# A change to a kernel

A Trainium2 kernel in raw Bass. Each change is traced through the code before it is run; then its result is given, and at the end why.

## The inputs

From the reference program:

~~~python
D_MODEL = 1024
BATCH = 1
SEQ = 1024
DEPTH = 1
PLE_DIM = 256
D_POOL = D_MODEL // 2
POOL_WINDOWS = (2, 4, 8, 16)
N_POOL_GROUPS = len(POOL_WINDOWS)
POOL_GROUP_DIM = D_POOL // N_POOL_GROUPS
SB_HEADS = 8
SB_HEAD_DIM = 64
D_SB = SB_HEADS * SB_HEAD_DIM
Q_BLOCK = 128
D_FF = ((8 * D_MODEL // 3 + 255) // 256) * 256
D_IN = D_POOL + 3 * D_SB + 2 * D_MODEL
RMS_EPS = 1e-6
A_HEADS = 8
A_HEAD_DIM = 64
A_WIDTH = A_HEADS * A_HEAD_DIM
DECAY_LORA = 64
ICLR_LORA = 64
DECAY_SCALE = 0.6065306597
GN_EPS = 64e-5
B_HEADS = 8
QK_NOPE_DIM = 64
QK_ROPE_DIM = 32
V_HEAD_DIM = 64
Q_LORA_RANK = 256
KV_LORA_RANK = 128
B_WIDTH = B_HEADS * V_HEAD_DIM
ROPE_THETA = 10000.0
NORM_EPS = 1e-6
N_BRANCHES = 2
SHIFT_COLS = 3 * A_WIDTH + DECAY_LORA + ICLR_LORA
IN_COLS = SHIFT_COLS + A_WIDTH + Q_LORA_RANK + KV_LORA_RANK + QK_ROPE_DIM + B_WIDTH + N_BRANCHES * D_MODEL
_drawn_inputs = setup_inputs
def setup_inputs(seed=0):
    out = dict(first_inputs(seed))
    for name, value in second_inputs(seed + 1).items():
        if name != "x":
            out[name + "_2"] = value
    return out
def setup_inputs(seed=0):
    import zlib
    import numpy as np
    out = dict(_drawn_inputs(seed))
    spreads = {}
    factors = {'pool_scale': 3.754,
     'norm_ple': 8.0,
     'b_gate_2': 8.0,
     'k_k_2': 48.2,
     'gn_bias_2': 57.728,
     'g_q_2': 8.0,
     'g_kv_2': 7.702,
     'w0_2': 3.371,
     'w_decay_up_2': 6.325,
     'w_iclr_up_2': 2.88,
     'k_a_2': 8.0,
     'gn_gain_2': 8.0}
    for name, (base, spread) in spreads.items():
        noise = np.random.default_rng([zlib.crc32(name.encode()), seed]).standard_normal(out[name].shape)
        drawn = base * np.exp(spread * noise) if base else spread * noise
        out[name] = __import__('jax').numpy.asarray(drawn.astype(out[name].dtype))
    for name, factor in factors.items():
        out[name] = (out[name] * factor).astype(out[name].dtype)
    return out
~~~

## The kernel

This version passes the check below. Parts that the changes do not touch are left out, as marked.

~~~python
from contextlib import ExitStack
import numpy as np
import concourse.bass as bass
from concourse import mybir
F32 = mybir.dt.float32
F32R = mybir.dt.float32r
I32 = mybir.dt.int32
ACT = mybir.ActivationFunctionType
ALU = mybir.AluOpType
AX = mybir.AxisListType
P = 128
D = 1024
S = 1024
# ... lines 14 to 20 stand in the diff
PAIRS = 4
HD = 64
FF = 2816
FF_TILES = FF // P
FF_CHUNKS = (8, 8, 6)
assert sum(FF_CHUNKS) == FF_TILES
GN_EPS = 64e-5
DECAY = 0.6065306597
CH = 64
NC = HALF // CH
LEVELS = 5
ROPE = 32
ROPE_THETA = 10000.0
MLA_SCALE = (HD + ROPE) ** -0.5
ROUND = 1.5 * 2.0 ** 23
TWO_PI = (6.28125, 1.93500518798828125e-3, 3.0199159819e-07)
PI_BELOW = 3.1415925
CONST = {}
_at = 0
for _name, _width in (("ident", P), ("mean", P), ("headsum", P),
                      ("sb_mask", P), ("mla_mask", P), ("pair_ident", HD), ("strict_t", HD), ("strict", HD),
                      ("incl_t", HD), ("lev0", HD), ("lev0_t", HD), ("lev1", HD), ("lev2", HD), ("lev3", HD),
                      ("lev4", HD), ("lev5", HD), ("rope_sum", P), ("pool_count", 64), ("reset", HALF),
                      ("rope", 8)):
    CONST[_name] = (_at, _at + _width)
    _at += _width
N_CONST = _at
VEC = {}
_at = 0
for _name, _width in (("norm_mix", 8), ("norm_ffn", 8), ("norm_ple", 8), ("norm_final", 8), ("pool_scale", 4),
                      ("g_pre", 8), ("g_post", 8), ("b_gate", 16), ("mu", 13), ("w0", 4), ("a0", 4), ("k_k", 4),
                      ("k_a", 4), ("r_k", 4), ("gn_gain", 4), ("gn_bias", 4), ("g_q", 2), ("g_kv", 1)):
    VEC[_name] = _at
    _at += _width
N_VEC = _at
BLK = {"pool": 0}
TILE = {"pool": 0}
def _stage(name, after, blocks, tiles):
    BLK[name] = BLK[after] + blocks
    TILE[name] = TILE[after] + tiles
_stage("sb", "pool", 4, 4)
_stage("merge", "sb", 16, 16)
_stage("out", "merge", 24, 32)
_stage("ffn", "out", 8, 8)
_stage("ple", "ffn", 2 * FF_TILES + KT * len(FF_CHUNKS), 2 * FF_TILES + KT * len(FF_CHUNKS))
_stage("mla", "ple", 16, 16)
_stage("rwkv", "mla", 4 + 2 * 4, 4 + 5 * 4)
_stage("merge2", "rwkv", 2 + 4 * 8, 2 + 10 * 4)
_stage("out2", "merge2", 8, 16)
_stage("end", "out2", 8, 8)
class Core:
    def __init__(self, nc, ctx):
        self.nc, self.ctx, self.sems = nc, ctx, {}
        self.ahead, self.half = {}, {}
    def sem(self, name):
        if name not in self.sems:
            self.sems[name] = self.ctx.enter_context(self.nc.semaphore(name))
        return self.sems[name]
    def at(self, name, offset, shape, dt=F32):
        return self.nc.alloc_sbuf_tensor_at(name, [P, *shape], dt, offset=offset)
def layout(nc, ctx):
    k = Core(nc, ctx)
    kb = 1024
    W = 16512
    K = W + 24 * kb
    H = K + 10 * kb
# ... lines 87 to 92 left out
    k.const = k.at("const", K, [N_CONST])
    k.vec = k.at("vec", V + 12 * kb, [N_VEC])
    k.one = k.at("one", V + 12 * kb + 4 * N_VEC, [1])
    k.h_hi = k.at("h_hi", H, [KT, S], F32R)
    k.h_lo = k.at("h_lo", H + 32 * kb, [KT, S], F32R)
    k.x = k.at("x_res", X, [KT, S])
    k.inv = k.at("inv", V, [S])
    k.tmp0 = k.at("tmp0", V + 4 * kb, [S])
    k.tmp1 = k.at("tmp1", V + 8 * kb, [S])
    k.tmp = [k.tmp0, k.tmp1]
    k.sq = [k.tmp0, k.tmp1]
    k.sq_ple = [k.at(f"sq_ple{n}", C + (24 + 4 * n) * kb, [S]) for n in range(2)]
    k.sumsq = k.at("sumsq", C + 56 * kb, [S])
    k.std = k.at("std", C + 60 * kb, [S])
    k.u_pad = k.at("u_pad", X, [16 + S])
    k.win = [k.at(f"win{n}", X + (n + 1) * 4160, [16 + S]) for n in range(2)]
    k.pooled = k.at("pooled", X + 3 * 4160, [S])
    k.ya_hi = k.at("ya_hi", C, [4, S], F32R)
    k.ya_lo = k.at("ya_lo", C + 16 * kb, [4, S], F32R)
    k.yb_hi = k.at("yb_hi", C + 32 * kb, [4, S], F32R)
    k.yb_lo = k.at("yb_lo", C + 48 * kb, [4, S], F32R)
    k.sb_q = [k.at(f"sb_q{h}", X + 4 * h * kb, [S]) for h in range(2)]
    k.sb_k = k.at("sb_k", X + 8 * kb, [S])
    k.sb_v = k.at("sb_v", X + 12 * kb, [KT, P])
    k.sb_a = k.at("sb_a", X + 16 * kb, [2, S])
    k.sb_f = k.at("sb_f", X + 24 * kb, [2, S])
    k.sb_vt = k.at("sb_vt", V + 4 * kb, [S])
    k.sb_o = k.at("sb_o", V + 4 * kb, [KT, P])
    k.sb_at = k.at("sb_at", V + 8 * kb, [2, HALF])
    k.merged = k.at("merged", X, [KT, S])
    k.x_again = k.at("x_again", C, [KT, S])
    k.hid_hi = k.at("hid_hi", C, [SUB, S], F32R)
    k.hid_lo = k.at("hid_lo", C + 32 * kb, [SUB, S], F32R)
    k.p_raw = k.at("p_raw", C + 16 * kb, [2, S])
    k.p_hi = k.at("p_hi", C, [2, S], F32R)
    k.p_lo = k.at("p_lo", C + 8 * kb, [2, S], F32R)
    k.cq_hi = k.at("cq_hi", X, [2, S], F32R)
    k.cq_lo = k.at("cq_lo", X + 8 * kb, [2, S], F32R)
    k.ckv_hi = k.at("ckv_hi", X + 16 * kb, [1, S], F32R)
    k.ckv_lo = k.at("ckv_lo", X + 20 * kb, [1, S], F32R)
    k.trig = k.at("trig", X + 24 * kb, [S])
    k.inv_q = k.at("inv_q", X + 28 * kb, [S])
    k.inv_kv = k.at("inv_kv", C, [S])
    k.mla_k = k.at("mla_k", C + 4 * kb, [S])
    k.mla_q = k.at("mla_q", C + 8 * kb, [S])
    k.mla_v = k.at("mla_v", C + 12 * kb, [2, KT, HD])
    k.mla_p = k.at("mla_p", C + 16 * kb, [2, S])
    k.mla_o = k.at("mla_o", C + 24 * kb, [KT, P])
    k.mla_gate = k.at("mla_gate", C + 28 * kb, [S])
    k.mla_vt = k.at("mla_vt", V + 4 * kb, [S])
    k.mla_out = k.at("mla_out", C + 32 * kb, [4, S])
    k.mla_pt = k.at("mla_pt", V + 8 * kb, [2, HALF])
    k.latent = k.at("latent", C + 32 * kb, [3, S])
    k.latent_sq = k.at("latent_sq", C + 44 * kb, [3, S])
    k.latent_std = k.at("latent_std", C + 56 * kb, [2, S])
    k.pos = k.at("pos", V + 4 * kb, [S], I32)
    k.angle = k.at("angle", V + 8 * kb, [S])
    k.turns = k.at("turns", X + 16 * kb, [S])
    k.pe_raw = k.at("pe_raw", X + 20 * kb, [S])
# ... lines 152 to 157 stand in the diff
    at = X + 3 * 4128
    k.rw_z = k.at("rw_z", at, [S])
    k.rw_sg = k.at("rw_sg", at + 4 * kb, [S])
    k.rw_b = k.at("rw_b", at + 8 * kb, [S])
    k.rw_kk = k.at("rw_kk", at + 12 * kb, [S])
    k.rw_centred = k.at("rw_centred", at + 16 * kb, [HALF])
    k.rw_s = k.at("rw_s", at + 18 * kb, [HD])
    k.rw_pc = k.at("rw_pc", at + 18 * kb + 256, [S // CH])
    assert at + 18 * kb + 320 <= C
    k.rw_up = k.at("rw_up", K + 4 * N_CONST + 32, [P])
    k.rw_d = k.at("rw_d", V + 4 * kb, [S])
    k.rw_e = k.at("rw_e", V + 8 * kb, [S])
    k.rw_t = [k.at(f"rw_t{n}", V + (4 + 2 * n) * kb, [HALF]) for n in range(3)]
    k.gate_out = k.at("gate_out", V + 4 * kb, [S])
    k.rw_rstd = k.at("rw_rstd", V + 10 * kb, [HALF])
    k.rw_l = k.at("rw_l", C, [S])
    k.rw_wdad = k.at("rw_wdad", C + 4 * kb, [S])
    k.rw_out = k.at("rw_out", C + 8 * kb, [2, HALF])
    at = C + 12 * kb
    for name in ("rp", "kkp", "bq", "kq", "be", "ke", "rkv"):
        k.ahead[name] = [k.at(f"rw_{name}{g}", at + 2 * g * kb, [NC, HD]) for g in range(2)]
        at += 4 * kb
    for name in ("lt", "akt", "xm", "xt", "t1", "arbt", "arkt", "kkp_tm", "v_tm", "be_tm", "ke_tm", "akv"):
        k.half[name] = k.at(f"rw_{name}", at, [NC, HD])
        at += 2 * kb
    assert at <= V
    for name, room in (("w1_t", "lt"), ("u0", "xm"), ("u", "t1"), ("s", "akt"), ("y", "akv")):
        k.half[name] = k.half[room]
    k.back = [k.at(f"back{n}", at, [S]) for n, at in enumerate([X + 4 * n * kb for n in (0, 1, 2, 5, 6)] + [C, C + 4 * kb])]
    k.yb2_hi, k.yb2_lo, k.ya2_hi, k.ya2_lo = (k.at(name, H + 16 * n * kb, [PAIRS, S], F32R)
                                              for n, name in enumerate(("yb2_hi", "yb2_lo", "ya2_hi", "ya2_lo")))
    k.x1_again = k.at("x1_again", C, [KT, S])
    k.dps = nc.alloc_psum_tensor("dps", [P, 2, S], F32)
    k.aps = nc.alloc_psum_tensor("aps", [P, 4, HALF], F32)
    return k
def const(k, name, lo=0, hi=P):
    a, b = CONST[name]
    return k.const[lo:hi, a:b]
def vec(k, name, n):
    return k.vec[:, bass.ds(n + VEC[name], 1)] if not isinstance(n, int) else k.vec[:, VEC[name] + n:VEC[name] + n + 1]
def one(t, n):
    return t[:, n, :] if isinstance(n, int) else t[:, bass.ds(n, 1), :].rearrange("p a t -> p (a t)")
def dense(k, pe, blk, slot, sub, rhs_hi, rhs_lo, n_k, pair, use, done, rows=P, ready=None,
          first=True, last=True):
    pe.wait_ge(k.sem("w_split"), blk + 1)
    if first:
        pe.wait_ge(k.sem(f"pair{pair}_out"), use + 1)
    for t in range(n_k):
        if ready is not None:
            pe.wait_ge(k.sem(ready[0]), ready[1] + t + 1)
        for n, (w, x) in enumerate(((k.w_hi, rhs_hi), (k.w_hi, rhs_lo), (k.w_lo, rhs_hi))):
            for h in range(2):
                mm = k.nc.tensor.matmul(k.dps[0:rows, pair, h * HALF:(h + 1) * HALF], w[:, slot, sub + t, 0:rows],
                                        x(t)[:, h * HALF:(h + 1) * HALF],
                                        start=first and t == 0 and n == 0, stop=last and t == n_k - 1 and n == 2)
    if done is not None:
        mm.then_inc(k.sem(done), 1)
def dense_part(k, pe, blk, slot, pair, use, done, lo, hi):
    if lo == 0:
        pe.wait_ge(k.sem("w_split"), blk + 1)
        pe.wait_ge(k.sem(f"pair{pair}_out"), use + 1)
    for n in range(lo, hi):
        t, h = n // 6, n % 2
        w, x = ((k.w_hi, k.h_hi), (k.w_hi, k.h_lo), (k.w_lo, k.h_hi))[n % 6 // 2]
        mm = k.nc.tensor.matmul(k.dps[:, pair, h * HALF:(h + 1) * HALF], w[:, slot, t, :], x[:, t, h * HALF:(h + 1) * HALF],
                                start=n < 2, stop=n >= 6 * KT - 2, skip_group_check=True)
    if hi == 6 * KT:
        mm.then_inc(k.sem(done), 1)
def stat(k, pe, norm):
    pe.wait_ge(k.sem("sumsq_done"), KT * (norm + 1) + 2)
    for h in range(2):
        mm = k.nc.tensor.matmul(k.aps[:, h, :], const(k, "mean"), k.sumsq[:, h * HALF:(h + 1) * HALF],
                                start=True, stop=True)
    mm.then_inc(k.sem("stat_done"), 1)
def fixed_wait(k, act):
    act.wait_ge(k.sem("vec_loaded"), 16)
def split_act(k, act, n, gain=None, src=None):
    src = k.x if src is None else src
    scale = 1.0 if gain is None else vec(k, gain, n)
    if not isinstance(n, int):
        fixed_wait(k, act)
    k.nc.scalar.activation(one(k.h_hi, n), one(src, n), ACT.Copy, scale=scale).then_inc(k.sem("h_hi_done"), 1)
def split_dve(k, dve, fill, n, gain=None, src=None):
    src = k.x if src is None else src
    dve.wait_ge(k.sem("h_hi_done"), n + (KT * fill + 1))
    if gain is None:
        ins = k.nc.vector.tensor_tensor(one(k.h_lo, n), one(src, n), one(k.h_hi, n).bitcast(F32), ALU.subtract)
    else:
        ins = k.nc.vector.scalar_tensor_tensor(one(k.h_lo, n), one(src, n), vec(k, gain, n),
                                               one(k.h_hi, n).bitcast(F32), ALU.mult, ALU.subtract)
    ins.then_inc(k.sem("h_lo_done"), 1)
def square_wait(k, act, norm, n):
    act.wait_ge(k.sem("sumsq_done"), n + (KT * norm + 1))
def square_act(k, act, norm, n, sq, waited=False):
    if not waited:
        square_wait(k, act, norm, n)
    if not isinstance(n, int) and not waited:
        fixed_wait(k, act)
    k.nc.scalar.activation(sq, one(k.x, n), ACT.Square).then_inc(k.sem("sq_done"), 1)
def sumsq_begin(k, dve, norm):
    if norm:
        dve.wait_ge(k.sem("stat_done"), norm)
    k.nc.vector.memset(k.sumsq[:, :], 0.0).then_inc(k.sem("sumsq_zero"), 1)
    dve.wait_ge(k.sem("sumsq_zero"), norm + 1)
def sumsq_dve(k, dve, norm, n, sq):
    dve.wait_ge(k.sem("sumsq_done"), n + (KT * norm + 2))
    dve.wait_ge(k.sem("sq_done"), n + (KT * norm + 1))
    k.nc.vector.tensor_tensor(k.sumsq[:, :], k.sumsq[:, :], sq, ALU.add).then_inc(k.sem("sumsq_done"), 1)
def inv_act(k, act, norm):
    act.wait_ge(k.sem("stat_done"), norm + 1)
    k.nc.scalar.activation(k.std[:, :], k.aps[:, 0:2, :].rearrange("p a b -> p (a b)"), ACT.Sqrt,
                           bias=EPS).then_inc(k.sem("std_done"), 1)
def inv_dve(k, dve, norm):
    dve.wait_ge(k.sem("std_done"), norm + 1)
    k.nc.vector.reciprocal(k.inv[:, :], k.std[:, :]).then_inc(k.sem("inv_done"), 1)
    dve.wait_ge(k.sem("inv_done"), norm + 1)
def rows(x):
    return lambda t: x[:, t, :]
def entry_act(k, act, x_t):
    for q in range(4):
        act.dma_start(k.x[:, 2 * q:2 * q + 2, :], x_t[:, 2 * q:2 * q + 2, :]).then_inc(k.sem(f"x_loaded{q}"), 16)
    act.wait_ge(k.sem("vec_loaded"), 16)
    for n in range(KT):
        if n % 2 == 0:
            act.wait_ge(k.sem(f"x_loaded{n // 2}"), 16)
# ... lines 283 to 288 stand in the diff
    for n in range(KT):
        split_dve(k, dve, 0, n, "norm_mix")
        sumsq_dve(k, dve, 0, n, k.sq[n % 2][:, :])
    inv_dve(k, dve, 0)
def pool_pe(k, pe):
    for g in range(POOL_GROUPS):
        dense(k, pe, BLK["pool"] + g, g % 2, 0, rows(k.h_hi), rows(k.h_lo), KT, g % 2, g // 2, "blk_done",
              ready=("h_lo_done", 0) if g == 0 else None)
        if g == 0:
            pe.wait_ge(k.sem("const_loaded"), 16)
            stat(k, pe, 0)
def pool_dve(k, dve):
    v = k.nc.vector
    dve.wait_ge(k.sem("const_loaded"), 16)
    v.memset(k.u_pad[:, 0:16], 0.0).then_inc(k.sem("u_zero"), 1)
    sums = 0
    for g, w in enumerate(WINDOWS):
        dve.wait_ge(k.sem("blk_done"), BLK["pool"] + g + 1)
        if g == 0:
            dve.wait_ge(k.sem("inv_done"), 1)
            dve.wait_ge(k.sem("u_zero"), 1)
        v.tensor_tensor(k.u_pad[:, 16:], k.dps[:, g % 2, :], k.inv[:, :], ALU.mult).then_inc(k.sem(f"pair{g % 2}_out"), 1)
        dve.wait_ge(k.sem(f"pair{g % 2}_out"), g // 2 + 2)
        src, reach, step = k.u_pad, 1, 1
        while step < w:
            dst = k.win[0] if src is not k.win[0] else k.win[1]
            v.tensor_tensor(dst[:, reach:], src[:, reach:], src[:, reach - step:16 + S - step],
                            ALU.add).then_inc(k.sem("win_done"), 1)
            sums += 1
            dve.wait_ge(k.sem("win_done"), sums)
            src, step = dst, 2 * step
            reach += step
        if g:
            dve.wait_ge(k.sem("pool_hi_done"), g)
        a = CONST["pool_count"][0] + 16 * g
        v.tensor_tensor(k.pooled[:, 0:16], src[:, 16:32], k.const[:, a:a + 16], ALU.mult).then_inc(k.sem("head_done"), 1)
        v.scalar_tensor_tensor(k.pooled[:, 16:], src[:, 32:], 1.0 / w, k.u_pad[:, 32:], ALU.mult,
                               ALU.subtract).then_inc(k.sem("body_done"), 1)
        dve.wait_ge(k.sem("head_done"), g + 1)
        v.tensor_tensor(k.pooled[:, 0:16], k.pooled[:, 0:16], k.u_pad[:, 16:32], ALU.subtract).then_inc(k.sem("pooled_done"), 1)
        dve.wait_ge(k.sem("pool_hi_done"), g + 1)
        v.tensor_tensor(k.ya_lo[:, g, :], k.pooled[:, :], k.ya_hi[:, g, :].bitcast(F32),
                        ALU.subtract).then_inc(k.sem("pool_lo_done"), 1)
def pool_act(k, act):
    for g in range(POOL_GROUPS):
        act.wait_ge(k.sem("body_done"), g + 1)
        act.wait_ge(k.sem("pooled_done"), g + 1)
        k.nc.scalar.activation(k.ya_hi[:, g, :], k.pooled[:, :], ACT.Copy).then_inc(k.sem("pool_hi_done"), 1)
UNITS = [(0, b) for b in range(KT)] + [(1, b) for b in range(KT - 1, -1, -1)]
N_UNITS = len(UNITS)
TURNS = [(u, first, min(4, b + 1 - first)) for u, (h, b) in enumerate(UNITS) for first in range(0, b + 1, 4)]
N_TURNS = len(TURNS)
UNIT_END = [max(g for g, t in enumerate(TURNS) if t[0] == u) for u in range(N_UNITS)]
HEAD_END = [max(g for g, t in enumerate(TURNS) if UNITS[t[0]][0] == h) for h in range(2)]
def unit_turns(u):
    return [g for g, t in enumerate(TURNS) if t[0] == u]
def sb_z(k, u):
    return k.aps[:, 2 * (u % 2):2 * (u % 2) + 2, :].rearrange("p a b -> p (a b)")
def sb_turned(k, g):
    return k.dps[:, 1 - g % 2, 0:HALF]
def sb_sums(k, h):
    return k.dps[:, 1 - h, HALF:]
# ... lines 351 to 356 stand in the diff
        dense(k, pe, blk + 1, 1, 0, rows(k.h_hi), rows(k.h_lo), KT, 1, use, "blk_done")
        dense(k, pe, blk + 2, 0, 0, rows(k.h_hi), rows(k.h_lo), KT, 0, use + 1, "blk_done")
        def scores(u):
            h, b = UNITS[u]
            if u >= 2:
                pe.wait_ge(k.sem("sb_beta_done"), i * N_UNITS + (u - 1))
            for lo in range(0, (b + 1) * P, HALF):
# ... lines 364 to 370 stand in the diff
            pe.wait_ge(k.sem("sb_a_done"), i * N_UNITS + (u + 1))
            if g >= 2:
                pe.wait_ge(k.sem("sb_at_done"), i * N_TURNS + (g - 1))
            for t in range(n):
                mm = k.nc.tensor.transpose(sb_turned(k, g)[:, t * P:(t + 1) * P], k.sb_a[:, u % 2, (first + t) * P:(first + t + 1) * P], ident)
            mm.then_inc(k.sem("sb_t_done"), 1)
        def values(g):
            u, first, n = TURNS[g]
            h, b = UNITS[u]
            pe.wait_ge(k.sem("sb_at_done"), i * N_TURNS + (g + 1))
            for t in range(n):
                mm = mul(sb_sums(k, h)[:, b * HD:(b + 1) * HD], k.sb_at[:, g % 2, t * P:(t + 1) * P],
                         k.sb_v[:, first + t, h * HD:(h + 1) * HD], start=g in (0, HEAD_END[0] + 1) and t == 0,
                         stop=first + t == b, skip_group_check=True)
            mm.then_inc(k.sem("sb_pv_done"), 1)
        pe.wait_ge(k.sem("pair0_out"), use + 2)
        pe.wait_ge(k.sem("pair1_out"), use + 2)
        pe.wait_ge(k.sem("sb_y_done"), i + 1)
        scores(0)
        pe.wait_ge(k.sem("pair0_out"), use + 3)
        for b in range(KT):
            mm = k.nc.tensor.transpose(k.aps[:, 2 + b // 4, (b % 4) * P:(b % 4 + 1) * P], k.sb_vt[:, b * P:(b + 1) * P], ident)
        mm.then_inc(k.sem("sb_vtr_done"), 1)
        pe.wait_ge(k.sem("sb_v_done"), i + 1)
        scores(1)
        for s in range(2, N_UNITS + 2):
            if s < N_UNITS:
                scores(s)
            for g in unit_turns(s - 2):
                turn(g)
                if g:
                    values(g - 1)
        values(N_TURNS - 1)
        pe.wait_ge(k.sem("pool_lo_done"), POOL_GROUPS)
        pe.wait_ge(k.sem("sb_o_done"), i * 2 + 1)
        dense(k, pe, blk + 3, 1, 0, lambda t: one(k.ya_hi, i), lambda t: one(k.ya_lo, i), 1, 1, use + 1, "blk_done")
        pe.wait_ge(k.sem("sb_o_done"), i * 2 + 2)
        for b in range(KT):
            mm = k.nc.tensor.transpose(k.aps[:, b // 4, b % 4 * P:(b % 4 + 1) * P], k.sb_o[:, b, :], ident)
        mm.then_inc(k.sem("sb_ot_done"), 1)
def sb_dve(k, dve):
    v = k.nc.vector
    v.memset(k.zero[:, :], 0.0)
    v.memset(k.sb_q[0][HD:P, :], 0.0)
    v.memset(k.sb_q[1][0:HD, :], 0.0).then_inc(k.sem("sb_pad_done"), 1)
    dve.wait_ge(k.sem("sb_pad_done"), 1)
    dve.sem_inc(k.sem("sb_y_done"), 1)
    with dve.Fori(0, PAIRS) as i:
        blk, use = i * 4 + BLK["sb"], i * 2 + TILE["sb"] // 2
        dve.wait_ge(k.sem("blk_done"), blk + 1)
        for h, head in enumerate(HEADS):
            ins = v.scalar_tensor_tensor(k.sb_q[h][head, :], k.dps[head, 0, :], HD ** -0.5, k.inv[head, :], ALU.mult, ALU.mult)
        ins.then_inc(k.sem("pair0_out"), 1)
        dve.wait_ge(k.sem("blk_done"), blk + 2)
        v.tensor_tensor(k.sb_k[:, :], k.dps[:, 1, :], k.inv[:, :], ALU.mult).then_inc(k.sem("pair1_out"), 1)
        dve.wait_ge(k.sem("blk_done"), blk + 3)
        v.tensor_tensor(k.sb_vt[:, :], k.dps[:, 0, :], k.inv[:, :], ALU.mult).then_inc(k.sem("pair0_out"), 1)
        for u in range(N_UNITS):
            w = (UNITS[u][1] + 1) * P
# ... lines 430 to 441 left out
        v.tensor_tensor(one(k.yb_lo, i), k.aps[:, 0:2, :].rearrange("p a b -> p (a b)"), one(k.yb_hi, i).bitcast(F32),
                        ALU.subtract).then_inc(k.sem("sb_y_done"), 1)
def sb_act(k, act):
    a = k.nc.scalar
    def copy(i, g):
# ... lines 447 to 450 left out
        a.activation(k.sb_at[:, g % 2, 0:n * P], sb_turned(k, g)[:, 0:n * P], ACT.Copy).then_inc(k.sem("sb_at_done"), 1)
    def take(i, h):
        act.wait_ge(k.sem("sb_pv_done"), i * N_TURNS + (HEAD_END[h] + 1))
        a.activation(k.sb_o[:, :, h * HD:(h + 1) * HD], sb_sums(k, h).rearrange("p (a b) -> p a b", a=KT), ACT.Copy).then_inc(k.sem("sb_o_done"), 1)
    with act.Fori(0, PAIRS) as i:
        act.wait_ge(k.sem("sb_vtr_done"), i + 1)
        for s in range(N_UNITS + 2):
            if s < N_UNITS:
                z, w = sb_z(k, s), (UNITS[s][1] + 1) * P
# ... lines 460 to 463 left out
            if s == 0:
                a.activation(k.sb_v[:, :, :].rearrange("p a b -> p (a b)"), k.aps[:, 2:4, :].rearrange("p a b -> p (a b)"),
                             ACT.Copy).then_inc(k.sem("sb_v_done"), 1)
# ... lines 467 to 478 left out
        a.activation(one(k.ya_hi, i), k.dps[:, 1, :], ACT.Copy, scale=vec(k, "pool_scale", i)).then_inc(k.sem("sb_ya_hi_done"), 1)
        act.wait_ge(k.sem("sb_ot_done"), i + 1)
        fixed_wait(k, act)
        a.activation(one(k.yb_hi, i), k.aps[:, 0:2, :].rearrange("p a b -> p (a b)"), ACT.Copy).then_inc(k.sem("sb_yb_hi_done"), 1)
# ... lines 483 to 569 left out
    before, blk, tile = 0, BLK["ffn"], TILE["ffn"]
    for c, n in enumerate(FF_CHUNKS):
        yield c, n, before, blk, tile, blk + 2 * n, tile + 2 * n
        before, blk, tile = before + n, blk + 2 * n + KT, tile + 2 * n + KT
def ffn_pe(k, pe):
    for c, n_f, before, blk, tile, blk_d, tile_d in ffn_places():
# ... lines 576 to 586 left out
    for c, n_f, before, blk, tile, blk_d, tile_d in ffn_places():
# ... lines 588 to 610 left out
def ffn_act(k, act):
    a = k.nc.scalar
    for c, n_f, before, blk, tile, blk_d, tile_d in ffn_places():
        with act.Fori(0, n_f) as i:
# ... lines 615 to 618 left out
            a.activation(one(k.hid_hi, i), k.tmp1[:, :], ACT.Copy).then_inc(k.sem("hid_hi_done"), 1)
# ... lines 620 to 654 left out
def ple_act(k, act, p_t):
# ... lines 656 to 659 left out
    for t in range(2):
        a.activation(k.p_hi[:, t, :], k.p_raw[:, t, :], ACT.Copy).then_inc(k.sem("p_hi_done"), 1)
# ... lines 662 to 690 left out
def latent_pe(k, pe):
    b = BLK["mla"]
    mul = k.nc.tensor.matmul
# ... lines 694 to 699 left out
    for h in range(2):
        mm = mul(k.aps[:, h, :], const(k, "rope_sum", HD, P), k.pe_raw[HD:P, h * HALF:(h + 1) * HALF], start=True, stop=True)
    mm.then_inc(k.sem("pe_sum_done"), 1)
    pe.wait_ge(k.sem("latent_sq_done"), 1)
    for h in range(2):
        mm = mul(k.aps[:, 2 + h, :], const(k, "mean"), k.latent_sq[:, 2, h * HALF:(h + 1) * HALF], start=True, stop=True)
# ... lines 706 to 708 left out
    for h in range(2):
        for n in range(2):
            mm = mul(k.aps[:, h, :], const(k, "mean"), k.latent_sq[:, n, h * HALF:(h + 1) * HALF], start=n == 0, stop=n == 1)
    mm.then_inc(k.sem("latent_stat_done"), 1)
def latent_dve(k, dve):
    v = k.nc.vector
    r = CONST["rope"][0]
    col = lambda n: k.const[:, r + n:r + n + 1]
# ... lines 717 to 741 left out
    v.reciprocal(k.inv_kv[:, :], k.latent_std[:, 0, :]).then_inc(k.sem("latent_inv_done"), 1)
    dve.wait_ge(k.sem("latent_hi_done"), 1)
    v.scalar_tensor_tensor(k.ckv_lo[:, 0, :], k.latent[:, 2, :], vec(k, "g_kv", 0), k.ckv_hi[:, 0, :].bitcast(F32),
                           ALU.mult, ALU.subtract).then_inc(k.sem("latent_lo_done"), 1)
    for n in range(2):
        dve.wait_ge(k.sem("latent_hi_done"), n + 2)
        v.scalar_tensor_tensor(k.cq_lo[:, n, :], k.latent[:, n, :], vec(k, "g_q", n), k.cq_hi[:, n, :].bitcast(F32),
                               ALU.mult, ALU.subtract).then_inc(k.sem("latent_lo_done"), 1)
    dve.wait_ge(k.sem("latent_std_done"), 2)
    v.reciprocal(k.inv_q[:, :], k.latent_std[:, 1, :]).then_inc(k.sem("latent_inv_done"), 1)
    dve.wait_ge(k.sem("latent_inv_done"), 2)
def latent_act(k, act):
    a = k.nc.scalar
    act.wait_ge(k.sem("angle_done"), 8)
    a.activation(k.trig[:, :], k.angle[:, :], ACT.Sin).then_inc(k.sem("sin_done"), 1)
    act.wait_ge(k.sem("pair1_out"), LATENT_USE + 2)
    a.activation(k.latent_sq[:, 2, :], k.latent[:, 2, :], ACT.Square).then_inc(k.sem("latent_sq_done"), 1)
    act.wait_ge(k.sem("pe_sum_done"), 1)
    a.activation(k.mla_k[HD:P, :], k.aps[HD:P, 0:2, :].rearrange("p a b -> p (a b)"), ACT.Copy).then_inc(k.sem("pe_key_done"), 1)
    a.activation(k.ckv_hi[:, 0, :], k.latent[:, 2, :], ACT.Copy, scale=vec(k, "g_kv", 0)).then_inc(k.sem("latent_hi_done"), 1)
    for n in range(2):
        act.wait_ge(k.sem(f"pair{n}_out"), LATENT_USE + 3)
        a.activation(k.latent_sq[:, n, :], k.latent[:, n, :], ACT.Square).then_inc(k.sem("latent_sq_done"), 1)
        a.activation(k.cq_hi[:, n, :], k.latent[:, n, :], ACT.Copy, scale=vec(k, "g_q", n)).then_inc(k.sem("latent_hi_done"), 1)
    for n, (bank, width) in enumerate(((2, 128), (0, 256))):
        act.wait_ge(k.sem("latent_stat_done"), n + 1)
        a.activation(k.latent_std[:, n, :], k.aps[:, bank:bank + 2, :].rearrange("p a b -> p (a b)"), ACT.Sqrt, bias=EPS,
                     scale=D / width).then_inc(k.sem("latent_std_done"), 1)
MLA_USE0 = LATENT_USE + 2
MLA_USES = 5
MLA_USE1 = LATENT_USE + 2
GROUPS = [(b, g, min(4, b + 1 - g)) for b in range(KT) for g in range(0, b + 1, 4)]
N_GROUPS = len(GROUPS)
def mla_pe(k, pe):
    mla_queries_pe(k, pe, 0, 0)
    mla_keys_pe(k, pe, 0, 0)
    with pe.Fori(0, PAIRS - 1) as i:
        mla_pair_pe(k, pe, i, False)
    mla_pair_pe(k, pe, PAIRS - 1, True)
def mla_block(i):
    return i * 2 + (BLK["mla"] + 4)
def mla_use(i, h):
    return i * MLA_USES + (MLA_USE0 + 2 * h)
def mla_queries_pe(k, pe, i, h):
    if h == 0:
        pe.wait_ge(k.sem("latent_lo_done"), 3)
    dense(k, pe, mla_block(i), 0, 3 * h, rows(k.cq_hi), rows(k.cq_lo), 2, 0, mla_use(i, h), "mla_proj_done")
def mla_keys_pe(k, pe, i, h):
    dense(k, pe, mla_block(i), 0, 3 * h + 2, rows(k.ckv_hi), rows(k.ckv_lo), 1, 0, mla_use(i, h) + 1, "blk_done" if h else "mla_proj_done")
def mla_pair_pe(k, pe, i, end):
    mul, ident = k.nc.tensor.matmul, const(k, "ident")
    for h in range(2):
        def scores(b):
            n = i * 16 + (8 * h + b + 1)
            r = b % 2
            if b >= 2:
                pe.wait_ge(k.sem("mla_exp_done"), n - 2)
            for lo in range(0, (b + 1) * P, HALF):
                hi = min(lo + HALF, (b + 1) * P)
# ... lines 801 to 807 stand in the diff
            c = i * 2 * N_GROUPS + (N_GROUPS * h + g)
            pe.wait_ge(k.sem("mla_exp_done"), i * 16 + (8 * h + b + 1))
            if g:
                pe.wait_ge(k.sem("mla_pt_done"), c)
            for t in range(n):
                mm = k.nc.tensor.transpose(k.dps[:, 1, t * P:(t + 1) * P], k.mla_p[:, b % 2, (first + t) * P:(first + t + 1) * P], ident)
            mm.then_inc(k.sem("mla_t_done"), 1)
        def values(g):
            b, first, n = GROUPS[g]
            pe.wait_ge(k.sem("mla_pt_done"), i * 2 * N_GROUPS + (N_GROUPS * h + g + 1))
            for t in range(n):
                mm = mul(k.dps[:, 1, HALF + b * HD:HALF + (b + 1) * HD], k.mla_pt[:, g % 2, t * P:(t + 1) * P],
                         k.mla_v[:, h, first + t, :], start=g == 0 and t == 0, stop=first + t == b, skip_group_check=True)
            mm.then_inc(k.sem("mla_pv_done"), 1)
        def ahead(step):
            if h == 0:
                step(k, pe, i, 1)
# ... lines 825 to 836 stand in the diff
        pe.wait_ge(k.sem("mla_v_done"), i * 2 + (h + 1))
        if h:
            pe.wait_ge(k.sem("mla_o_done"), i * 2 + 1)
        g = 0
        for s in range(2, KT + 2):
            if s < KT:
                scores(s)
            elif s == KT:
                ahead(mla_queries_pe)
            else:
                ahead(mla_keys_pe)
            while g < N_GROUPS and GROUPS[g][0] == s - 2:
                turn(g)
                if g:
                    values(g - 1)
                g += 1
        values(N_GROUPS - 1)
        if h == 0:
            dense(k, pe, mla_block(i) + 1, 1, 0, rows(k.h_hi), rows(k.h_lo), KT, 0, i * MLA_USES + (MLA_USE0 + 4), "blk_done")
    pe.wait_ge(k.sem("mla_o_done"), i * 2 + 2)
    for b in range(KT):
        mm = k.nc.tensor.transpose(k.aps[:, 2 + b // 4, b % 4 * P:(b % 4 + 1) * P], k.mla_o[:, b, :], ident)
    mm.then_inc(k.sem("mla_yt_done"), 1)
def mla_dve(k, dve):
    dve.sem_inc(k.sem("mla_out_done"), 1)
    mla_proj_dve(k, dve, 0, 0)
    with dve.Fori(0, PAIRS - 1) as i:
        mla_pair_dve(k, dve, i, False)
    mla_pair_dve(k, dve, PAIRS - 1, True)
def mla_proj_dve(k, dve, i, h):
    v = k.nc.vector
    use = mla_use(i, h)
    dve.wait_ge(k.sem("mla_proj_done"), i * 3 + (2 * h + 1))
    v.tensor_tensor(k.mla_q[:, :], k.dps[:, 0, :], k.inv_q[:, :], ALU.mult).then_inc(k.sem("pair0_out"), 1)
    dve.wait_ge(k.sem("pair0_out"), use + 2)
    v.tensor_tensor(k.mla_q[HD:P, :], k.mla_q[HD:P, :], k.trig[HD:P, :], ALU.mult).then_inc(k.sem("mla_q_done"), 1)
    if h:
        dve.wait_ge(k.sem("blk_done"), mla_block(i) + 1)
    else:
        dve.wait_ge(k.sem("mla_proj_done"), i * 3 + 2)
    v.tensor_tensor(k.mla_k[0:HD, :], k.dps[0:HD, 0, :], k.inv_kv[0:HD, :], ALU.mult).then_inc(k.sem("mla_k_done"), 1)
    v.tensor_tensor(k.mla_vt[HD:P, :], k.dps[HD:P, 0, :], k.inv_kv[HD:P, :], ALU.mult).then_inc(k.sem("pair0_out"), 1)
def mla_pair_dve(k, dve, i, end):
    v = k.nc.vector
    for h in range(2):
        for b in range(KT):
            n = i * 16 + (8 * h + b + 1)
            r = b % 2
            dve.wait_ge(k.sem("mla_s_done"), n)
            v.tensor_reduce(k.mla_max[:, r, 0:1], k.aps[:, 2 * r:2 * r + 2, :].rearrange("p a b -> p (a b)")[:, 0:(b + 1) * P],
                            AX.X, ALU.max).then_inc(k.sem("mla_max_done"), 1)
            dve.wait_ge(k.sem("mla_max_done"), n)
            v.tensor_scalar(k.mla_max[:, r, 1:2], k.mla_max[:, r, 0:1], -MLA_SCALE, None, ALU.mult).then_inc(k.sem("mla_neg_done"), 1)
        if h == 0:
            mla_proj_dve(k, dve, i, 1)
        elif not end:
            mla_proj_dve(k, dve, i + 1, 0)
        dve.wait_ge(k.sem("mla_exp_done"), i * 16 + 8 * (h + 1))
        v.reciprocal(k.mla_sum[:, 1, h, :], k.mla_sum[:, 0, h, :]).then_inc(k.sem("mla_rsum_done"), 1)
        dve.wait_ge(k.sem("mla_rsum_done"), i * 2 + (h + 1))
        dve.wait_ge(k.sem("mla_pv_done"), i * 2 * N_GROUPS + N_GROUPS * (h + 1))
        v.tensor_tensor(k.mla_o[:, :, h * HD:(h + 1) * HD], k.dps[:, 1, HALF:2 * HALF].rearrange("p (a b) -> p a b", a=KT),
# ... lines 899 to 904 left out
    v.tensor_tensor(one(k.mla_out, i), k.aps[:, 2:4, :].rearrange("p a b -> p (a b)"), k.mla_gate[:, :], ALU.mult).then_inc(k.sem("mla_out_done"), 1)
    dve.wait_ge(k.sem("mla_out_done"), i + 2)
def mla_act(k, act):
    a = k.nc.scalar
    with act.Fori(0, PAIRS) as i:
        for h in range(2):
            act.wait_ge(k.sem("mla_vtr_done"), i * 2 + (h + 1))
            a.activation(k.mla_v[:, h, :, :].rearrange("p a b -> p (a b)"), k.dps[:, 1, 0:HALF], ACT.Copy).then_inc(k.sem("mla_v_done"), 1)
            g = 0
            for s in range(KT + 2):
                while g < N_GROUPS and GROUPS[g][0] == s - 2:
# ... lines 916 to 920 left out
                    a.activation(k.mla_pt[:, g % 2, 0:w], k.dps[:, 1, 0:w], ACT.Copy).then_inc(k.sem("mla_pt_done"), 1)
                    g += 1
                if s < KT:
# ... lines 924 to 926 left out
                    a.activation(k.mla_p[:, r, 0:(s + 1) * P], k.aps[:, 2 * r:2 * r + 2, :].rearrange("p a b -> p (a b)")[:, 0:(s + 1) * P],
# ... lines 928 to 934 left out
        self.sem, self.names = sem, names
# ... lines 936 to 959 left out
class Half:
    def __init__(self, k, i, g):
        self.k, self.i, self.g = k, i, g
        self.tokens = slice(g * HALF, (g + 1) * HALF)
    def at(self, steps, name):
        n = len(steps.names)
        return self.i * (2 * n) + (self.g * n + steps.names.index(name) + 1)
    def wait(self, engine, steps, name):
        engine.wait_ge(self.k.sem(steps.sem), self.at(steps, name))
def bank(k, name):
    return k.aps[:, PRODUCTS.names.index(name) % BANKS, :]
# ... lines 971 to 975 left out
def masked(k, name):
    return const(k, name).rearrange("p (a b) -> p a b", a=1).to_broadcast([P, NC, HD])
def both(k, out, lhs, rhs, start=True, stop=True):
    for head in HEADS:
        mm = k.nc.tensor.matmul(out[head], lhs[head], rhs[head], start=start, stop=stop, skip_group_check=True)
    return mm
def rw_pe(k, pe):
    mul = k.nc.tensor.matmul
# ... lines 984 to 995 left out
def rw_pair_pe(k, pe, i, before):
    mul = k.nc.tensor.matmul
    blk, use0, use1 = rw_block(i), i * RW_USES + (RW_USE0 + 1), i * RW_USES + RW_USE1
    pe.wait_ge(k.sem("rw_up_loaded"), i * 16 + 16)
    for n, (use, done) in enumerate(((use0, "rw_w_done"), (use1, "rw_a_done"))):
        pe.wait_ge(k.sem(f"pair{n}_out"), use + 2)
        for h in range(2):
            mm = mul(k.dps[:, n, h * HALF:(h + 1) * HALF], k.rw_up[HEADS[n], :], k.rw_wdad[HEADS[n], h * HALF:(h + 1) * HALF],
# ... lines 1004 to 1006 left out
    for h in range(2):
        mm = mul(k.aps[:, h, :], const(k, "headsum"), k.rw_e[:, h * HALF:(h + 1) * HALF], start=True, stop=True)
# ... lines 1009 to 1016 left out
def rw_half_pe(k, pe, u, before, tiles):
# ... lines 1018 to 1023 left out
        for at in range(filled, min(filled + n, 6 * KT * len(tiles))):
# ... lines 1025 to 1027 left out
    def free(name):
# ... lines 1029 to 1034 left out
    def turned(name, lhs):
        ident = const(k, "pair_ident")
        fill(1)
        for c in range(NC):
            mm = both(k, bank(k, name)[:, c * CH:(c + 1) * CH], lhs[:, c, :], ident)
        mm.then_inc(product, 1)
    u.wait(pe, AHEAD, "rk")
    k.nc.tensor.matmul(bank(k, "rk"), const(k, "headsum"), flat(made["rkv"]), start=True, stop=True).then_inc(product, 1)
# ... lines 1043 to 1048 left out
    free("ak_t")
    each_chunk("ak_t", made["kq"], made["kkp"])
    free("rb_t")
    each_chunk("rb_t", made["bq"], made["rp"])
    free("rk_t")
    each_chunk("rk_t", made["kq"], made["rp"])
    free("kkp_tm")
    turned("kkp_tm", made["kkp"])
    free("v_tm")
    fill(1)
    for c in range(NC):
        t = slice(u.g * HALF + c * CH, u.g * HALF + (c + 1) * CH)
        mm = both(k, bank(k, "v_tm")[:, c * CH:(c + 1) * CH], k.rw_v[:, t], const(k, "pair_ident"))
# ... lines 1062 to 1064 left out
    free("akv")
    u.wait(pe, COPIES, "v_tm")
    each_chunk("akv", m["akt"], m["v_tm"])
    free("be_tm")
    turned("be_tm", made["be"])
    free("ke_tm")
    turned("ke_tm", made["ke"])
    for l in LEVEL_STEPS:
        free(f"t{l}")
# ... lines 1074 to 1077 left out
        if l < LEVELS:
            free(f"x{l}")
            each_chunk(f"x{l}", m["xt"], m["t1"], FILL_LEVEL)
        free(f"xt{l}")
        each_chunk(f"xt{l}", m["t1"], m["xt"], FILL_LEVEL)
    free("u0")
# ... lines 1084 to 1086 left out
    free("w1_t")
# ... lines 1088 to 1091 left out
    for c in range(NC):
        at = slice(c % 2 * HD, (c % 2 + 1) * HD)
        u.wait(pe, VALUES, f"s{c - 1}" if c else "s_in")
        fill(FILL_S)
        both(k, k.aps[:, 0, at], m["w1_t"][:, c, :], m["s"][:, c, :]).then_inc(product, 1)
        both(k, k.aps[:, 1, at], m["ke_tm"][:, c, :], m["v_tm"][:, c, :], stop=False)
        u.wait(pe, VALUES, f"u{c}")
        fill(FILL_U)
        both(k, k.aps[:, 1, at], m["be_tm"][:, c, :], m["u"][:, c, :], start=False).then_inc(product, 1)
    if before is not None:
        before.wait(pe, Y_COPIES, "std")
    for c in range(NC):
        t = slice(c * CH, (c + 1) * CH)
        fill(FILL_Y)
        both(k, k.aps[:, 3, t], m["s"][:, c, :], made["rp"][:, c, :], stop=False)
        both(k, k.aps[:, 3, t], m["v_tm"][:, c, :], m["arkt"][:, c, :], start=False, stop=False)
        mm = both(k, k.aps[:, 3, t], m["u"][:, c, :], m["arbt"][:, c, :], start=False)
    mm.then_inc(k.sem("rw_y_product"), 1)
    fill(6 * KT * len(tiles))
def rw_result_pe(k, pe, u, name):
    src, wait = {"mean": (flat(k.half["y"]), (Y_COPIES, "y")), "var": (k.rw_out[:, u.g, :], (Y_COPIES, "sq"))}[name]
    u.wait(pe, *wait)
    k.nc.tensor.matmul(k.aps[:, 3, :], const(k, "headsum"), src, start=True, stop=True).then_inc(k.sem("rw_y_product"), 1)
# ... lines 1115 to 1140 left out
def rw_pair_dve(k, dve, i, before):
# ... lines 1142 to 1157 left out
    for h in range(2):
        t = slice(h * HALF, (h + 1) * HALF)
        v.tensor_tensor_scan(k.rw_l[:, t], const(k, "reset"), k.rw_sg[:, t], 0.0, ALU.mult, ALU.add).then_inc(k.sem("rw_l_done"), 1)
# ... lines 1161 to 1187 left out
def rw_ahead_dve(k, dve, u, steps):
# ... lines 1189 to 1193 left out
    mul = lambda name, x, y: v.tensor_tensor(out[name], x, y, ALU.mult)
    for n in steps:
        name = AHEAD.names[n]
        if name == "rp":
            u.wait(dve, EXPS, "p")
            ins = mul("rp", k.rw_r[:, ts], p[:, :])
        elif name == "kkp":
            u.wait(dve, EXPS, "pp")
            ins = mul("kkp", k.rw_kk[:, ts], pp[:, :])
        elif name == "bq":
            u.wait(dve, EXPS, "q")
            ins = mul("bq", k.rw_b[:, ts], q[:, :])
        elif name == "kq":
            ins = mul("kq", k.rw_k[:, ts], q[:, :])
# ... lines 1208 to 1210 left out
        elif name == "be":
            u.wait(dve, EXPS, "e")
            ins = mul("be", k.rw_b[:, ts], p[:, :])
        elif name == "ke":
            ins = mul("ke", k.rw_k[:, ts], p[:, :])
# ... lines 1216 to 1258 left out
def rw_chunks_dve(k, dve, u):
# ... lines 1260 to 1265 left out
    for c in range(NC):
        at = slice(c % 2 * HD, (c % 2 + 1) * HD)
        u.wait(dve, PRODUCTS, f"w1s{c}")
        v.scalar_tensor_tensor(m["u"][:, c, :], k.aps[:, 0, at], -1.0, m["u0"][:, c, :], ALU.mult, ALU.subtract).then_inc(made, 1)
# ... lines 1270 to 1274 left out
        v.scalar_tensor_tensor(out, m["s"][:, c, :], pc, k.aps[:, 1, at], ALU.mult, ALU.add).then_inc(made, 1)
def rw_result_dve(k, dve, u, step):
# ... lines 1277 to 1279 left out
    if step == "centred":
        u.wait(dve, Y_PRODUCTS, "mean")
        v.scalar_tensor_tensor(y[:, :], k.aps[:, 3, :], -1.0 / HD, flat(k.half["y"]), ALU.mult, ALU.add).then_inc(made, 1)
# ... lines 1283 to 1300 left out
def rw_act(k, act, w_up, branches, gates):
# ... lines 1302 to 1314 left out
    a.activation(k.ya2_hi[:, PAIRS - 1, :], k.rw_out[:, :, :].rearrange("p a b -> p (a b)"), ACT.Copy).then_inc(k.sem("branch_hi_done"), 1)
    gate_load(k, act, 0, 1, gates)
def rw_pair_act(k, act, i, before, w_up, branches, gates):
# ... lines 1318 to 1330 left out
    a.activation(k.rw_d[:, :], k.aps[:, 0:2, :].rearrange("p a b -> p (a b)"), ACT.Sqrt).then_inc(k.sem("rw_kk_root_done"), 1)
# ... lines 1332 to 1350 left out
def rw_gate_act(k, act, u, n, gates):
# ... lines 1352 to 1359 left out
    k.nc.scalar.activation(k.gate_out[:, :], k.dps[:, pair, :], ACT.Copy).then_inc(k.sem(f"pair{pair}_out"), 1)
# ... lines 1361 to 1364 left out
def rw_half_act(k, act, u, before, after, branches, gates):
# ... lines 1366 to 1368 left out
    def copy(name):
        u.wait(act, PRODUCTS, name)
        a.activation(flat(m[name]), bank(k, name), ACT.Copy).then_inc(k.sem("rw_copy"), 1)
# ... lines 1372 to 1401 left out
def rw_result_act(k, act, u, step):
    a = k.nc.scalar
    done = k.sem("rw_y_copy")
    if step == "y":
        u.wait(act, Y_PRODUCTS, "y")
        a.activation(flat(k.half["y"]), k.aps[:, 3, :], ACT.Copy).then_inc(done, 1)
# ... lines 1408 to 1411 left out
    else:
        u.wait(act, Y_PRODUCTS, "var")
        a.activation(k.rw_rstd[:, :], k.aps[:, 3, :], ACT.Sqrt, bias=GN_EPS, scale=1.0 / HD).then_inc(done, 1)
# ... lines 1415 to 1429 left out
def back_act(k, act):
    act.wait_ge(k.sem("blk_done"), BLK["merge2"])
    for n in range(BACK):
        act.wait_ge(k.sem(f"branch_loaded{n}"), 16)
        k.nc.scalar.activation(back_tile(k, n)[0], k.back[n][:, :], ACT.Copy).then_inc(k.sem("branch_hi_done"), 1)
# ... lines 1435 to 1529 left out
def stream_sync(k, sp, w_stream, n_blk, consts):
    for s in range(2):
        sp.dma_start(k.w_raw[:, s], w_stream[s]).then_inc(k.sem(f"w_loaded{s}"), 16)
    sp.dma_start(k.const[:, :], consts).then_inc(k.sem("const_loaded"), 16)
# ... lines 1534 to 1559 left out
def program(nc, ctx, t, n_blk, out):
# ... lines 1561 to 1563 left out
    def _(sp):
        sp.dma_start(k.vec[:, :], t["vec"]).then_inc(k.sem("vec_loaded"), 16)
        stream_sync(k, sp, t["w_stream"], n_blk, t["const"])
# ... lines 1567 to 1620 left out
def constants():
    c = np.zeros((P, N_CONST), np.float32)
# ... lines 1623 to 1625 left out
    put("ident", p == q)
    put("mean", 1.0 / D)
    put("headsum", p // HD == q // HD)
    put("sb_mask", np.where(q >= p, NEG, 0.0))
    put("mla_mask", np.where(q > p, NEG, 0.0))
# ... lines 1631 to 1642 left out
    put("reset", (np.arange(HALF) % CH != 0)[None, :])
# ... lines 1644 to 1658 left out
        b, at = np.zeros((P, SUB, P), np.float32), 0
# ... lines 1660 to 1729 left out
def kernel(**inputs):
# ... lines 1731 to 1733 left out
    arrays = {"x_t": np.ascontiguousarray(tiles(i["x"][0].T)), "p_t": np.ascontiguousarray(tiles(i["p"][0, 0].T)),
              "w_stream": stream(i), "vec": vectors(i), "const": constants(),
# ... lines 1736 to 1747 left out
~~~

## The check

Each version is built for the chip and then run in the instruction-level simulator with its race detector on. The run must end, and the outputs must be finite and agree with the reference within bounds. A version can fail by a data race, a semaphore race, a deadlock, NaN or inf, wrong values, a read of memory that it has not written, or a refusal by the build. The simulator fills memory that was never written with NaN and refuses most reads of bytes that still belong to an earlier tile.

## Change 1, to the kernel above

~~~diff
--- before.py
+++ after.py
@@ -14,7 +14,7 @@
 HALF = 512
 KT = D // P
 SUB = 8
-NEG = -1.0e30
+NEG = -2.0 ** 100
 EPS = 1e-6
 POOL_GROUPS = 4
 WINDOWS = (2, 4, 8, 16)
@@ -152,6 +152,9 @@
     free = V + 12 * kb + 4 * N_VEC + 32
     k.mla_max = k.at("mla_max", free, [2, 2])
     k.mla_sum = k.at("mla_sum", free + 32, [2, 2, KT])
+    k.ident_r = k.at("ident_r", free + 160, [P], F32R)
+    k.sb_mask_r = k.at("sb_mask_r", free + 160 + 512, [P], F32R)
+    k.mla_mask_r = k.at("mla_mask_r", K + 4 * N_CONST + 32 + 512, [P], F32R)
     k.zero = k.at("zero", free + 160, [1])
     k.rw_pad = [k.at(f"rw_{name}", X + 4128 * n, [S + 1]) for n, name in enumerate("rkv")]
     k.rw_r, k.rw_k, k.rw_v = (t[:, 1:S + 1] for t in k.rw_pad)
@@ -283,6 +286,9 @@
         split_act(k, act, n, "norm_mix")
         square_act(k, act, 0, n, k.sq[n % 2][:, :])
     inv_act(k, act, 0)
+    act.wait_ge(k.sem("const_loaded"), 16)
+    for out, name in ((k.ident_r, "ident"), (k.sb_mask_r, "sb_mask"), (k.mla_mask_r, "mla_mask")):
+        k.nc.scalar.activation(out[:, :], const(k, name), ACT.Copy).then_inc(k.sem("masks_done"), 1)
 def entry_dve(k, dve):
     dve.wait_ge(k.sem("vec_loaded"), 16)
     sumsq_begin(k, dve, 0)
@@ -351,6 +357,7 @@
 def sb_pe(k, pe):
     mul, ident = k.nc.tensor.matmul, const(k, "ident")
     pe.wait_ge(k.sem("sb_pad_done"), 1)
+    pe.wait_ge(k.sem("masks_done"), 3)
     with pe.Fori(0, PAIRS) as i:
         blk, use = i * 4 + BLK["sb"], i * 2 + TILE["sb"] // 2
         dense(k, pe, blk, 0, 0, rows(k.h_hi), rows(k.h_lo), KT, 0, use, "blk_done")
@@ -364,7 +371,7 @@
                 hi = min(lo + HALF, (b + 1) * P)
                 mm = mul(sb_z(k, u)[:, lo:hi], k.sb_q[h][:, b * P:(b + 1) * P], k.sb_k[:, lo:hi],
                          start=True, stop=False, skip_group_check=True)
-            mm = mul(sb_z(k, u)[:, b * P:(b + 1) * P], ident, const(k, "sb_mask"), start=False, stop=True, skip_group_check=True)
+            mm = mul(sb_z(k, u)[:, b * P:(b + 1) * P], k.ident_r[:, :], k.sb_mask_r[:, :], start=False, stop=True, skip_group_check=True)
             mm.then_inc(k.sem("sb_z_done"), 1)
         def turn(g):
             u, first, n = TURNS[g]
@@ -801,7 +808,7 @@
                 mm = mul(k.aps[:, 2 * r + lo // HALF, 0:hi - lo], k.mla_q[:, b * P:(b + 1) * P], k.mla_k[:, lo:hi],
                          start=True, stop=False, skip_group_check=True)
             at = b * P % HALF
-            mm = mul(k.aps[:, 2 * r + b * P // HALF, at:at + P], ident, const(k, "mla_mask"), start=False, stop=True, skip_group_check=True)
+            mm = mul(k.aps[:, 2 * r + b * P // HALF, at:at + P], k.ident_r[:, :], k.mla_mask_r[:, :], start=False, stop=True, skip_group_check=True)
             mm.then_inc(k.sem("mla_s_done"), 1)
         def turn(g):
             b, first, n = GROUPS[g]
@@ -825,12 +832,11 @@
             elif not end:
                 step(k, pe, i + 1, 0)
         pe.wait_ge(k.sem("pair0_out"), mla_use(i, h) + 3)
-        for b in range(KT):
-            mm = mul(k.dps[:, 1, b * HD:(b + 1) * HD], k.mla_vt[HD:P, b * P:(b + 1) * P], const(k, "ident", HD, P)[:, HD:P],
-                     start=True, stop=True)
-        mm.then_inc(k.sem("mla_vtr_done"), 1)
         pe.wait_ge(k.sem("mla_q_done"), i * 2 + (h + 1))
         scores(0)
+        for b in range(KT):
+            mm = k.nc.tensor.transpose(k.dps[:, 1, b * HD:(b + 1) * HD], k.mla_vt[HD:P, b * P:(b + 1) * P], const(k, "ident", HD, P)[:, HD:P])
+        mm.then_inc(k.sem("mla_vtr_done"), 1)
         if h == 0:
             pe.wait_ge(k.sem("mla_out_done"), i + 1)
         scores(1)
~~~

### Trace

1. Hunks in order.
 - `NEG` goes from -1.0e30 to -2.0 ** 100; it feeds both masks.
 - `layout` adds `ident_r` at `free + 160`, `sb_mask_r` at `free + 672` and `mla_mask_r` at `K + 4 * N_CONST + 544`, each 128 F32R values (512 bytes per partition). `k.zero` stays at `free + 160`.
 - `entry_act` adds a wait on `const_loaded` and three Copy activations, each adding 1 to `masks_done`.
 - `sb_pe` waits `masks_done` at 3, and its mask matmul reads `ident_r` and `sb_mask_r`.
 - The `mla_pair_pe` mask matmul reads `ident_r` and `mla_mask_r`.
 - Eight value-turning matmuls into `dps[:, 1, 0:512]` become transposes and move after `scores(0)`.

2. `NEG`. Two to the power 100 is about 1.27e30, finite in fp32. A power of two has an empty mantissa, so a shortened-mantissa copy keeps it exactly. Times 1.0 it stays finite, and adding it to a score leaves a large negative number. This raises no overflow.

3. Space near `K`. The constant widths are 5 x 128 = 640, 11 x 64 = 704, then 128, 64, 512 and 8: 2056 floats, 8224 bytes. `rw_up` starts at K + 8256 and ends at K + 8768. `mla_mask_r` covers K + 8768 to K + 9280. `H = K + 10 * kb` is K + 10240, so it ends below `H` and touches no printed neighbour.

4. Space near `V`. The vector widths sum to 112, so 448 bytes, and `free` = V + 12288 + 448 + 32 = V + 12768. `sb_mask_r` ends at V + 12768 + 672 + 512 = V + 13952. The lines defining `X`, `C` and `V` are left out. If the regions pack as H 64 KiB, X 32 KiB, C 64 KiB, then K = 41088, H = 51328, X = 116864, C = 149632 and V = 215168. The end is 229120 against 229376 (224 KiB), 256 bytes spare. The printed lines show no overflow, though the total rests on that packing.

5. Neighbours at `free`. `mla_max` has 4 floats at `free`. `mla_sum` has 2 x 2 x 8 = 32 floats, from `free + 32` to `free + 160`. `ident_r` takes `free + 160` to `free + 672`. But `k.zero = k.at("zero", free + 160, [1])` occupies `free + 160` to `free + 164`, which is exactly column 0 of `ident_r` on all 128 partitions. Does anything write `zero` after `ident_r` is made?

6. Writer of `zero`: `v.memset(k.zero[:, :], 0.0)` opens `sb_dve`. Writer of `ident_r`: the first added activation in `entry_act`, from `const(k, "ident")`, giving column 0 the value 1.0 on partition 0 and 0 elsewhere. Which lands last? Before `sb_dve`, `pool_dve` waits `pool_hi_done` at 1 through 4. Those increments come from `pool_act`, whose activations follow the mask copies on the ScalarE queue. The Trainium skill's PSUM page calls the ScalarE queue strict FIFO, and the increment fires on completion of its instruction. The memset is therefore behind the copy, and the value that stays is 0.0. The two writes are ordered, so this is no data race.

7. Readers. `sb_pe` waits `sb_pad_done` at 1, raised by the third memset on VectorE, a strict FIFO too, after the one on `zero`. It also waits `masks_done` at 3, met once by exactly three increments. So every read of `ident_r` on TensorE sees column 0 as zeros. No printed line rewrites it later, including before the mla stage.

8. Effect. A matmul gives `lhsT.T @ rhs`, so out[m, n] = sum over p of ident_r[p, m] * mask[p, n]. For m = 1..127 this is mask[m, n]. For m = 0 it is 0 for every n. The first query of each 128-block gets no mask.
 - Stick-breaking: unit u = 0, b = 0: row 0 should hold NEG in all 128 columns (`q >= p`) and now holds raw scores. Query 0 attends to itself and 127 later tokens instead of nothing. Middle unit b = 4: token 512 gains keys 512..639. Last block b = 7: token 896 gains 896..1023.
 - Latent attention: mask `q > p`; row 0 of each block should admit key 0 of its block and all earlier ones. It now admits 127 future keys, in both the maximum and the exponentials.
 The values stay finite. Eight tokens in every head of both attentions are wrong, and later token-mixing stages carry them on.

9. Operands of the mask matmul. Both operands are F32R in SBUF, produced by a ScalarE Copy into F32R as `h_hi` is. Output and stationary widths are 128, in one bank. The group opens with fp32 products and closes with F32R ones; both accumulate as fp32. `start=False` meets bits set by the score matmul at those columns, so it adds. The Trainium skill does not say whether a 4-byte fp32 memset into an F32R operand is refused; 0.0 needs no rounding in any case.

10. `entry_act` wait. `const_loaded` reaches 16 from SP's DMA after the first weight loads, none waiting on ScalarE. `stat` on TensorE needs the same load for `inv_act`, so the added wait adds no cycle.

11. Moved transposes. `pair0_out` at `mla_use + 3` is still waited before them and covers `mla_vt` and `mla_k`. `scores(0)` writes `aps` banks 0 and 1, the transposes write `dps` bank 2, so they do not meet. Input is [64, 128], identity [64, 64], both at partition 64, output [128, 64], fp32. ScalarE waits `mla_vtr_done` before its copy, and TensorE issues that without waiting on ScalarE's result, so no cycle arises. No wait was removed with the block.

12. Ranking. The certain fault on every schedule is the zeroed column of `ident_r`. Space near the end of `V` and a builder objection are only possible. The expected failure is finite output that disagrees with the reference because eight query rows lose their causal mask.

Verdict before the run: it gives wrong values (chance of passing: 5 in 100).

### Result

The version read memory that it had not written, or went out of bounds.

~~~text
RuntimeError: Attempt to read data for sbuf tensor ident_r_114 (id: 71) accessed memory that's potentially conflicting with
  - zero_117 (line 80, 
~~~

## Trying a fix

Step 5 found it: `ident_r_114` (id 71) is the new tensor at `free + 160`, and `zero_117`, allocated through line 80's return in `Core.at`, shares its first four bytes. The message is cut after line 80. The repair gives `zero` bytes of its own, past `sb_mask_r`.

~~~diff
--- before.py
+++ after.py
@@ -156,5 +156,5 @@
     k.sb_mask_r = k.at("sb_mask_r", free + 160 + 512, [P], F32R)
     k.mla_mask_r = k.at("mla_mask_r", K + 4 * N_CONST + 32 + 512, [P], F32R)
-    k.zero = k.at("zero", free + 160, [1])
+    k.zero = k.at("zero", free + 160 + 1024, [1])
     k.rw_pad = [k.at(f"rw_{name}", X + 4128 * n, [S + 1]) for n, name in enumerate("rkv")]
     k.rw_r, k.rw_k, k.rw_v = (t[:, 1:S + 1] for t in k.rw_pad)
~~~

`ident_r` and `sb_mask_r` fill `free + 160` to `free + 1184`, and `zero` now takes the four bytes from there, so column 0 of `ident_r` keeps its 1.0. The new end is V + 13956, likely 229124 of 229376 bytes if the regions pack as the trace supposes. The refused read could have hidden a fault in the F32R mask matmuls or in the moved transposes, but their waits, banks and shapes recount cleanly. A pass is likely. Chance of passing: 88 in 100.

The patched version passed the check.

The run confirms that the overlap was the only thing that failed this check; the patched version was not run on a chip. The patch cures the fault and gives up nothing: both F32R masks and the moved transposes stay, and no wait is added. The printed lines show no second place to mend. The end at 229124 still rests on the assumed packing.

## Why change 1 failed

The deciding rule is in the check's description: most reads of bytes that still belong to an earlier tile are refused. Here that tile is `zero`: `v.memset(k.zero[:, :], 0.0)` takes the bytes under its own name after `ident_r` is written and before the mask matmul reads `k.ident_r[:, :]`, likely first in `scores(0)` of `sb_pe`. Before the change `mla_sum` ended at exactly `free + 160`, where `zero` began, and no mask tensor lay there.

A chip would be harmed too (not run): output row 0 of each 128-query block gets no mask, so eight queries per head attend to keys they should not see, with finite but wrong results. This assumes that `program`, whose calls are left out, runs the entry, pool and `sb` functions in that order on each engine.

The trace in hindsight. Steps 5 to 8 found the shared bytes, the order of the two writes and the effect on the numbers. The false step is 12: it expected finite wrong output, although no output is reached. Step 7 follows the data as a chip would, and step 12 carried that over to a simulator that does not deliver the read. Steps 5 to 7 already held all that is needed for the refusal.

The recounts hold: 112 vector floats, 2056 constant floats, `mla_mask_r` from K + 8768 to K + 9280, and `sb_mask_r` ending at V + 13952. In the patched version `zero` follows it and ends at V + 13956. Step 11 has a slip that changes nothing: `scores(0)` covers 128 columns, so in `aps` it writes only bank 0, not banks 0 and 1. The runs showed no second fault.

To carry over. When a change places new tensors at hand-written offsets, list the byte range of every tensor declared near them, those declared after included. If another name writes part of a range after its owner has last written it and before those bytes are read under the owner's name, this simulator refuses most such reads before a wrong value can appear.
